# A change to a kernel

A Trainium2 kernel in raw Bass for eight cores. Each change is traced through the code before it is run; then its result is given, and at the end why.

## The inputs

From the reference program:

~~~python
D_MODEL = 2048
BATCH = 8
SEQ = 2048
DEPTH = 1
M_HEADS = 4
M_DH = 256
M_W = M_HEADS * M_DH
CONV_K = 4
CHUNK = 64
A_HEADS = 8
A_NOPE = 128
A_ROPE = 64
A_DV = 128
A_DQK = A_NOPE + A_ROPE
A_W = A_HEADS * A_DV
Q_LORA = 512
KV_LORA = 512
ROPE_THETA = 10000.0
Q_BLOCK = 128
N_MEM = 256
C_HEADS = 4
C_DH = 256
C_W = C_HEADS * C_DH
N_BRANCH = 3
EPS = 1e-6
IN_SPLITS = (2 * M_W, M_W, M_W, M_W, M_HEADS, M_HEADS,
             Q_LORA, KV_LORA, A_ROPE, A_W,
             C_W, C_W,
             N_BRANCH * D_MODEL)
IN_DIM = sum(IN_SPLITS)
kernel_name = "hybrid_mlstm_mla_memory_gated"
def setup_inputs(seed: int = 0) -> dict:
    key = jax.random.key(seed)
    ks = jax.random.split(key, 24)
    f32 = jnp.float32
    def nrm(k, shape, fan_in):
        return jax.random.normal(k, shape, f32) * (fan_in ** -0.5)
    def gain(k, shape):
        return 1.0 + 0.02 * jax.random.normal(k, shape, f32)
    x = jax.random.normal(ks[0], (BATCH, SEQ, D_MODEL), f32)
    mem = jax.random.normal(ks[1], (BATCH, N_MEM, D_MODEL), f32)
    start = jax.random.randint(ks[2], (BATCH, 1), 0, 4096, dtype=jnp.int32)
    positions = start + jnp.arange(SEQ, dtype=jnp.int32)[None, :]
    return {
        "x": x,
        "mem": mem,
        "positions": positions,
        "w_in": nrm(ks[3], (DEPTH, D_MODEL, IN_DIM), D_MODEL),
        "b_igate": 0.1 * jax.random.normal(ks[4], (DEPTH, M_HEADS), f32),
        "b_fgate": 3.0 + 3.0 * jax.random.uniform(ks[5], (DEPTH, M_HEADS), f32),
        "conv_w": nrm(ks[6], (DEPTH, CONV_K, 2 * M_W), CONV_K),
        "conv_b": 0.02 * jax.random.normal(ks[7], (DEPTH, 2 * M_W), f32),
        "mh_norm": gain(ks[8], (DEPTH, M_W)),
        "cq_norm": gain(ks[9], (DEPTH, Q_LORA)),
        "w_uq": nrm(ks[10], (DEPTH, Q_LORA, A_HEADS * A_DQK), Q_LORA),
        "ckv_norm": gain(ks[11], (DEPTH, KV_LORA)),
        "w_ukv": nrm(ks[12], (DEPTH, KV_LORA, A_HEADS * (A_NOPE + A_DV)), KV_LORA),
        "mem_norm": gain(ks[13], (DEPTH, D_MODEL)),
        "w_mem_kv": nrm(ks[14], (DEPTH, D_MODEL, 2 * C_W), D_MODEL),
        "w_br_m": nrm(ks[15], (DEPTH, M_W, D_MODEL), M_W),
        "w_br_a": nrm(ks[16], (DEPTH, A_W, D_MODEL), A_W),
        "w_br_c": nrm(ks[17], (DEPTH, C_W, D_MODEL), C_W),
        "w_out": nrm(ks[18], (DEPTH, D_MODEL, D_MODEL), D_MODEL),
        "norm": gain(ks[19], (DEPTH, D_MODEL)),
        "final_norm": gain(ks[20], (D_MODEL,)),
    }
~~~

## The kernel

This version passes the check below. Parts that the changes do not touch are left out, as marked.

~~~python
import math
import contextlib
import numpy as np
import concourse.bass as bass
import concourse.mybir as mybir
from concourse.bass_utils import run_bass_kernel_spmd
F32 = mybir.dt.float32
BF16 = mybir.dt.bfloat16
I32 = mybir.dt.int32
AF = mybir.ActivationFunctionType
ALU = mybir.AluOpType
S = 2048
D = 2048
NT = 16
# ... lines 15 to 26 left out
    def up(self, *key):
        self.n += 1
        self.val[key] = self.n
        return self.sem, 1
    def at(self, *key):
        return self.sem, self.known.get(key, 0)
# ... lines 33 to 39 left out
    def up(self, *key):
        i = self.n % len(self.sems)
        self.n += 1
        self.count[i] += 16
        self.val[key] = (i, self.count[i])
        return self.sems[i], 16
    def at(self, *key):
        i, v = self.known.get(key, (0, 0))
        return self.sems[i], v
# ... lines 49 to 51 left out
    def wait_ge(self, sem, v):
        if v > self.met.get(id(sem), 0):
            self.met[id(sem)] = v
            self.e.wait_ge(sem, v)
class Place:
    def __init__(self, name, i):
        self.name, self.i, self.gone = name, i, None
    def take(self, *gives_up):
        was, self.gone = self.gone, gives_up
        return was
class Plan:
    LAG = 12
    def __init__(self):
        self.steps, self.tick, self.late, self.drip = [], 0, [], []
    def do(self, *step):
        self.steps.append(step)
    def pe(self, n, *step):
        self.tick += n
        while self.late and self.late[0][0] <= self.tick:
            self.steps.append(self.late.pop(0)[1])
        while self.drip and self.drip[0][0] <= self.tick:
            self.drip.pop(0)[1]()
        self.steps.append(step)
    def store(self, place, step, lag=LAG):
        due = self.tick + lag
        i = len(self.late)
        while i and self.late[i - 1][0] > due:
            i -= 1
        self.late.insert(i, (due, step, place))
    def settle(self, place):
        for i in range(len(self.late), 0, -1):
            if self.late[i - 1][2] is place:
                for _ in range(i):
                    self.steps.append(self.late.pop(0)[1])
                return
# ... lines 87 to 95 left out
def mix(a, b, total_a, total_b):
    done_a = done_b = 0.0
    live_a = live_b = True
    while live_a or live_b:
        if live_a and (not live_b or done_a / total_a <= done_b / total_b):
            c = next(a, None)
            if c is None:
                live_a = False
                continue
            done_a += c
        else:
            c = next(b, None)
            if c is None:
                live_b = False
                continue
            done_b += c
        yield c
def run(g):
    return sum(g)
def rotate(lst):
    state = [0]
    def nxt():
        v = lst[state[0] % len(lst)]
        state[0] += 1
        return v
    return nxt
class Unit:
    def __init__(self, no, form, w, src, KC, at, bank, gone, c0=0, M=128, n=512):
        self.no, self.form, self.w, self.src, self.KC, self.at = no, form, w, src, KC, at
        self.bank, self.gone, self.c0, self.M, self.n = bank.i, gone, c0, M, n
I_V, I_QK, I_MEM = 0, 2, 3
I_OZ = (10, 13, 15, 18)
I_KI, I_CQ, I_UQ = 11, 12, (16, 17, 14)
I_CKV, I_UK, I_CQC, I_UV, I_AZ, I_CZ = 19, (20, 22), (24, 26), (23, 25), (21, 27), (28, 29)
# ... lines 130 to 136 stand in the diff
XO_FORMER = {4: 2, 5: 3, 6: 1, 7: 0}
MLA = [(h, qb, kt) for h in range(8) for qb in range(4) for kt in range(4 * qb + 4)]
# ... lines 139 to 142 left out
        self.P, self.n, self.got, self.left, self.final = P, 0, set(), {}, {}
# ... lines 144 to 169 left out
def make_plan():
    P = Plan()
    W = Weights(P)
    units = []
    banks = [Place("bank", i) for i in range(8)]
    busy = set()
    stored = {}
    need = {}
    def places(name, n):
        return [Place(name, i) for i in range(n)]
    def bankset(*idx):
        return rotate([banks[i] for i in idx])
    all8 = bankset(*range(8))
    def new_unit(form, w, src, KC, at, bank, gives_up, c0=0, M=128, n=512):
        u = Unit(len(units), form, w, src, KC, at, bank, bank.take(*gives_up), c0, M, n)
        units.append(u)
        W.final[w] = u.no
        return u
    def unit(form, w, src, KC, at, bank, gives_up, then, c0=0, M=128, n=512, mid=None):
# ... lines 189 to 198 left out
    def store(group, place, *step, lag=Plan.LAG):
        P.store(place, ("store", group) + step, lag)
        stored[group] = stored.get(group, 0) + 1
    def full(group, n):
        if stored.get(group, 0) != n:
            raise RuntimeError("a load of %s stands before its stores" % (group,))
        if any(s[1][1] == group for s in P.late):
            P.flush()
# ... lines 207 to 209 left out
        for half in range(2):
# ... lines 211 to 214 left out
        slot = v16()
# ... lines 216 to 226 left out
    W.n = 1
# ... lines 228 to 231 left out
        bank = all8()
        gone = bank.take("gspread", n)
        P.pe(1, "gspread", n, bank.i, gone)
    P.do("xin", 2)
    for tt in range(3, 5):
# ... lines 237 to 246 left out
    for tt in range(18):
# ... lines 248 to 315 left out
        for tt in range(NT):
# ... lines 317 to 327 left out
        gone = ob.take("stored", "KRT", 0, 0)
        for tb in range(4):
# ... lines 330 to 334 left out
    def lat_stream(name, iw, bank, tbank, ahead=1):
        W.use(iw, ahead)
        late, scales = [], []
        for tt in range(NT):
# ... lines 339 to 373 left out
        was, was2 = b.take("gate_b"), b2.take("gate_g")
# ... lines 375 to 403 left out
        bank = bankset(4, 5, 6, 7)
# ... lines 405 to 426 left out
    d2_banks = bankset(0, 1)
# ... lines 428 to 511 left out
    def gate_block(name, iw, blk, bank):
        W.use(iw)
        for tt in range(NT):
            def ev(u):
                t32, o = t32s(), t16s()
                P.settle(o)
                P.do("gate_out", name, blk, tt, u, t32.i, t32.take("gate_out", name, blk, tt),
                     o.i, o.take("stored", name, blk, tt))
                store((name, blk), o, tt, o.i)
            yield from unit("tm", iw, "h", 16, tt, bank(), ("gate_out", name, blk, tt), ev)
# ... lines 522 to 678 left out
    def light():
        for c in mlstm():
            yield 3.53 * c
        yield from mla()
# ... lines 683 to 748 stand in the diff
            for i in range(2):
                full(("ACC", 2 * p + i), 2)
            s = accs[p % 2]
            P.do("acc_load", p, s.i, s.take(*(("merged", 0, p, 1, 0) if p < 7 else ("last_merged", 0, 1, 0))))
# ... lines 753 to 822 stand in the diff
            if p == 7:
# ... lines 824 to 836 left out
        def at(u, *step):
            hooks.setdefault(u, []).append(step)
# ... lines 839 to 858 left out
        for u, (n4, t8, ends, last) in enumerate(order):
# ... lines 860 to 885 left out
def emit(steps, final, known):
    nc = bass.Bass("TRN2", target_bir_lowering=False)
    def din(name, shape, dt=F32):
        return nc.dram_tensor(name, list(shape), dt, kind="ExternalInput").ap()
    def dscr(name, shape, dt=BF16):
        return nc.dram_tensor(name, list(shape), dt, kind="Internal").ap()
# ... lines 892 to 932 left out
    ACC_d = dscr("ACC", [16, 128, 1024], F32)
# ... lines 934 to 943 left out
    def past(gone):
        if gone is None:
            return unit_done.sem, 0
        return sigs[gone[0]].at(*gone[1:])
    turned, spread, unit_done, lat_turned, gate_pe = (signal(n) for n in ("turned", "spread", "unit_done", "lat_turned", "gate_pe"))
    ml_a, ml_c, ml_f, ml_j = (signal(n) for n in ("ml_a", "ml_c", "ml_f", "ml_j"))
    scored, pv, ha_turned = (signal(n) for n in ("scored", "pv", "ha_turned"))
    cr_scored, cr_pv, hc_turned = (signal(n) for n in ("cr_scored", "cr_pv", "hc_turned"))
    gate_m, branch_d = (signal(n) for n in ("gate_m", "branch_d"))
# ... lines 953 to 957 left out
    exp_, cr_exp, hcT_, sg_, xo_sq, snap = (signal(n) for n in ("exp", "cr_exp", "hcT", "sg", "xo_sq", "snap"))
# ... lines 959 to 966 left out
    o_, xo_, xo_fin = (signal(n) for n in ("o", "xo", "xo_fin"))
    csum, sform, tform, last_merged = (signal(n) for n in ("csum", "sform", "tform", "last_merged"))
    halves, rstd_x, vm_ones, lat_rstd, qr_sum, neg, mv_ones, ml_mask, qeb_, ml_pow = (
        signal(n) for n in ("halves", "rstd_x", "vm_ones", "lat_rstd", "qr_sum", "neg", "mv_ones", "ml_mask", "qeb", "ml_pow"))
    added, merged, rstd_o = (signal(n) for n in ("added", "merged", "rstd_o"))
    wt = landing("wt", 12)
    stored = landing("stored", 16)
    loaded = landing("loaded", 16)
    pe, act, dve, pool, sp = (Queue(e) for e in (nc.tensor, nc.scalar, nc.vector, nc.gpsimd, nc.sync))
# ... lines 976 to 982 left out
    def tiles(name, shape, dt, *ats):
        return [tile("%s%d" % (name, i), shape, dt, at) for i, at in enumerate(ats)]
    bk = [es.enter_context(nc.psum_tensor("bk%d" % i, [128, 512], F32)) for i in range(8)]
# ... lines 986 to 995 left out
    hT = tiles("hT", [128, 16, 1024], BF16, 2592, 35360)
# ... lines 997 to 1021 left out
    mm = tile("mm", [128, 512], F32, 156736)
# ... lines 1023 to 1068 left out
    Pc = tiles("Pc", [128, 512], BF16, *(64032 + 1024 * i for i in range(4)))
    hct = tiles("hct", [128, 256], BF16, *(100960 + 512 * i for i in range(4)))
# ... lines 1071 to 1085 stand in the diff
            16: 123488, 17: 76384, 18: A, 19: B, 20: 133792, 21: A, 22: 171008, 23: 133792, 24: B, 25: 171008, 26: A, 27: B, 28: A, 29: B}
    w_was = {3: 0, 4: 1, 5: 2, 6: 3, 7: 4, 8: 5, 9: 6, 10: 7, 12: 9, 13: 8, 14: 11, 15: 10, 18: 12, 19: 15, 21: 18, 22: 13, 23: 20,
# ... lines 1088 to 1093 left out
    for i in range(2):
        w_src[I_UK[i]], w_src[I_UV[i]] = wUK_d[i], wUV_d[i]
        w_src[I_AZ[i]], w_src[I_CQC[i]], w_src[I_CZ[i]] = wA_d[12 + i], wA_d[14 + i], wA_d[16 + i]
    wt_t = {i: tile("w%d" % i, [128] + list(w_src[i].shape[1:]), BF16, w_at[i]) for i in range(N_W)}
    def rows(ap, n=1024):
        return ap.rearrange("p k n -> p (k n)").rearrange("p (a b) -> p a b", b=n)
    def pe_program():
# ... lines 1101 to 1110 stand in the diff
            t0, n = (u.at * 512, u.n) if u.form == "fm" else (u.at * 128, 128)
            if u.src == "h":
                x = hT[t0 // 1024][:, kc, t0 % 1024:t0 % 1024 + n]
            elif u.src == "mem":
                x = memnT[:, kc, t0:t0 + n]
# ... lines 1116 to 1118 left out
        for step in steps:
# ... lines 1120 to 1126 left out
            elif kind == "turn":
                tt, half, b, gone = a
# ... lines 1129 to 1131 left out
                for k in range(8):
                    kk = half * 8 + k
                    ins = t.transpose(out=b16(b)[:, k, :], in_=xb[tt % 3][:, kk * 128:(kk + 1) * 128], identity=identb[:])
                ins.then_inc(*turned.up(tt, half))
            elif kind == "mm":
                u, k0, k1 = a
                if k0 == 0:
                    pe.wait_ge(*past(u.gone))
                    if u.form in ("fm", "tm"):
                        if u.src in ("h", "mem"):
                            t0, n = (u.at * 512, u.n) if u.form == "fm" else (u.at * 128, 128)
                            first = t0 // 128 + (NT if u.src == "mem" else 0)
                            for tt in range(first, first + n // 128):
                                pe.wait_ge(*hT_act.at(tt))
                                pe.wait_ge(*hT_dve.at(tt))
                        else:
# ... lines 1148 to 1158 stand in the diff
                b, M, n = bk[u.bank], u.M, 512 if u.form != "fm" else u.n
                for kc in range(k0, k1):
                    if u.form in ("fm", "tm"):
                        pe.wait_ge(*wt.at("w", u.w, kc * 4 // u.KC if u.w in BIG else 0))
                    elif u.form == "out":
                        pe.wait_ge(*wt.at("wo", u.src, u.w, kc // 4))
                    l, m = operands(u, kc)
                    ins = t.matmul(b[0:M, 0:n], lhsT=l, rhs=m, start=(kc == 0), stop=(kc == u.KC - 1))
# ... lines 1167 to 1210 stand in the diff
            elif kind == "lat_turn":
                name, tt, slot, b, gone = a
                pe.wait_ge(*past(gone))
                pe.wait_ge(*lat_scale.at(name, tt))
                for k in range(4):
                    ins = t.transpose(out=b16(b)[:, k, :], in_=t16[slot][:, k * 128:(k + 1) * 128], identity=identb[:])
                ins.then_inc(*lat_turned.up(name, tt))
            elif kind == "gate_turn":
# ... lines 1219 to 1221 left out
                pe.wait_ge(*loaded.at("identf"))
                for tt in range(NT):
                    ins = t.transpose(out=bk[b][:, tt * 8:(tt + 1) * 8], in_=gif[0:8, tt * 128:(tt + 1) * 128], identity=identf[0:8, 0:8])
# ... lines 1225 to 1355 left out
    def act_program():
        e = nc.scalar
        squares = []
        for step in steps:
# ... lines 1360 to 1504 left out
            elif kind == "gate_out":
                name, blk, tt, u, t, gone, _, _ = a
# ... lines 1507 to 1509 left out
            elif kind == "scores":
                n, b, _, p, gone = a
# ... lines 1512 to 1516 left out
                act.wait_ge(*stored.at("HM", 1, 14))
                e.activation(out=Pa[p][:, 0:cols], in_=bk[b][:, 0:cols], func=AF.Exp, scale=1.0 / math.sqrt(192.0)).then_inc(*exp_.up(n))
            elif kind == "cr_scores":
                si, mt, b, _, p, gone = a
                act.wait_ge(*cr_scored.at(si, mt))
                act.wait_ge(*past(gone))
                act.wait_ge(*unit_done.at(final[I_CZ[1]]))
                e.activation(out=Pc[p][:], in_=bk[b][:, 0:512], func=AF.Exp, scale=1.0 / 16).then_inc(*cr_exp.up(si, mt))
            elif kind == "cr_turn":
                si, q4, _, b, _, o, gone = a
# ... lines 1527 to 1542 stand in the diff
                act.wait_ge(*csum.at(n, "%d%d" % (i + 1, j + 1)))
                e.activation(out=q_t[q][:], in_=q_t[q][:], func=AF.Tanh, scale=0.5).then_inc(*sg_.up(n, i, j))
            elif kind == "xo":
# ... lines 1546 to 1549 left out
                else:
                    act.wait_ge(*unit_done.at(final[I_CZ[1]]))
# ... lines 1552 to 1558 left out
    def dve_program():
        e = nc.vector
        def stt_(out, in0, scalar, in1, op0, op1):
            return e.scalar_tensor_tensor(out=out, in0=in0, scalar=scalar, in1=in1, op0=op0, op1=op1)
        for step in steps:
# ... lines 1564 to 1566 left out
            elif kind == "gspread":
                n, b, _ = a
# ... lines 1569 to 1790 left out
            elif kind == "ha":
# ... lines 1792 to 1801 left out
                stt_(hat[o][:], bk[2 + qt % 4][:, 0:128], stB[sc][:, 0:1], az[h % 2][:, qt, :], ALU.mult, ALU.mult).then_inc(*ha_.up(h, qt))
            elif kind == "ha_turn":
                h, qb, _, b, _, o, gone = a
                dve.wait_ge(*ha_turned.at(h, qb))
# ... lines 1806 to 1808 left out
            elif kind == "hc":
# ... lines 1810 to 1812 left out
                dve.wait_ge(*gate_out.at("CZ", 1, 15))
                e.reciprocal(out=stC[sc][:, 0:1], in_=bk[2 + q4][:, 256:257]).then_inc(*hc_inv.up(si, q4))
                dve.wait_ge(*hc_inv.at(si, q4))
# ... lines 1816 to 1881 stand in the diff
                dve.wait_ge(*past(gone))
                e.tensor_tensor(out=q_t[out][:], in0=bk[b][:, 0:512], in1=q_t[q][:], op=ALU.add).then_inc(*csum.up(n, name))
            elif kind == "ow":
                n, (i, j), q, b, s, gone = a
                dve.wait_ge(*sg_.at(n, i, j))
                dve.wait_ge(*branch_d.at(n, i, j))
# ... lines 1888 to 1892 left out
                stt_(dst, q_t[q][:], 1.0, bk[b][:, 0:512], ALU.add, ALU.mult).then_inc(*o_.up(n, i, j))
# ... lines 1894 to 1923 left out
    def pool_program():
# ... lines 1925 to 1934 left out
        for step in steps:
# ... lines 1936 to 2026 left out
            elif kind == "gp_load":
# ... lines 2028 to 2033 left out
                _, p, b = GP_SEQ[n]
                fetch(rows(wgp[n % 2][:, k, :]), rows(wGP_d[3 * p + b][:, k, :]), "gp", n, piece)
            elif kind == "added":
# ... lines 2037 to 2040 left out
                if th == 0:
                    pool.wait_ge(*loaded.at("acc", p, i))
                else:
                    pool.wait_ge(*o_.at(n - 1, i, j))
                e.tensor_tensor(out=acc[s][:, i, cols], in0=acc[s][:, i, cols], in1=q_t[q][:], op=ALU.add).then_inc(*added.up(th, p, i, j))
            elif kind == "merged":
                n, (i, j), q, s = a
                th, p, b = GP_SEQ[n]
                if p == 7:
                    continue
                cols = slice(j * 512, (j + 1) * 512)
                pool.wait_ge(*o_.at(n, i, j))
                pool.wait_ge(*added.at(th, p, i, j))
# ... lines 2054 to 2059 stand in the diff
            elif kind == "wo_load":
                th, n4, q = a
# ... lines 2062 to 2067 stand in the diff
                    pool.wait_ge(*branch_d.at(22 if th == 0 else 46, 1, 0))
                elif n4 == 2:
                    pool.wait_ge(*gate_m.at(23 if th == 0 else 47, "M5"))
                else:
                    pool.wait_ge(*branch_d.at(23 if th == 0 else 47, 1, 0))
                k = slice(4 * q, 4 * q + 4)
                fetch(rows(wos[n4][:, k, :]), rows(wOUT_d[n4][:, k, :]), "wo", th, n4, q)
            elif kind == "finish":
                th, t8, _ = a
# ... lines 2077 to 2079 left out
                e.tensor_tensor(out=sc[:, 2:4], in0=sc[:, 4:6], in1=sc[:, 6:8], op=ALU.add).then_inc(*rstd_o.up(th, t8, 0))
# ... lines 2081 to 2084 left out
    def sp_program():
# ... lines 2086 to 2089 left out
        def store(dst, src, *key):
            sp.wait_ge(*stored.oldest())
            e.dma_start(out=dst, in_=src).then_inc(*stored.up(*key))
        def landed(*keys):
            for key in keys:
                sp.wait_ge(*stored.at(*key))
        for step in steps:
# ... lines 2097 to 2137 left out
            elif kind == "store":
# ... lines 2139 to 2159 left out
                elif name == "QRT":
                    g, two, hh, slot = rest
                    sp.wait_ge(*qr_sum.at(g, 3, two))
                    store(QRv[two][4 * g + hh], ob[slot][hh * 32:(hh + 1) * 32, :], "QRT", g, two, hh)
                elif name in ("QNT", "KNT", "CQT"):
                    r, tb, slot = rest
# ... lines 2166 to 2176 left out
                elif name == "HM":
                    gg, = rest
                    h0, g = 2 * (gg // 8), gg % 8
# ... lines 2180 to 2182 left out
                elif name == "HA":
                    half, (h, slot) = group[1], rest
                    sp.wait_ge(*haT_.at(h, 2 * half + 1))
                    store(HAT_d[h * 128:(h + 1) * 128, half * 1024:(half + 1) * 1024], haT[slot][:], "HA", half, h)
                elif name == "HC":
                    si, slot = rest
                    h, qb = CROSS[si]
# ... lines 2190 to 2198 stand in the diff
                tc_, cols = slice(g * 256, (g + 1) * 256), slice(h0 * 256, (h0 + 2) * 256)
                if gg < 2:
                    sp.wait_ge(*unit_done.at(final[I_UQ[1]]))
                    sp.wait_ge(*qr_mul.at(1, 3, 3))
                    landed(*(("QRT", 1, two, hh) for two in range(2) for hh in range(4)), ("BH",))
# ... lines 2204 to 2261 left out
            elif kind == "hb_load":
                b, th = a
                if b == 0:
                    landed(*(("HM", th, gg) for gg in range(16) if gg % 8 // 4 == th))
                elif b == 1:
                    landed(*(("HA", th, h) for h in range(8)))
# ... lines 2268 to 2274 stand in the diff
                    sp.wait_ge(*hc_.at(15, 3))
                    sp.wait_ge(*pv.at(len(MLA) - 1))
                else:
                    sp.wait_ge(*unit_done.at(final["out", 0, (0, 1, 3)[b]]))
                src = (HMT_d, HAT_d, HCT_d)[b]
                load(hbs[3 if (b, th) == (0, 0) else b][:], src[:, th * 1024:(th + 1) * 1024].rearrange("(k p) t -> p k t", p=128), "hb", b, th)
            elif kind == "gfin_load":
                th, = a
                sp.wait_ge(*gate_m.at(23 if th == 0 else 47, "M4"))
                load(gfin[:], gf_d, "gfin", th)
            elif kind == "acc_load":
# ... lines 2286 to 2292 stand in the diff
            elif kind == "xo_load":
                th, t8 = a
# ... lines 2295 to 2301 stand in the diff
                        landed(("out", 0, 7, 0))
                r0 = (th * 8 + t8) * 128
                load(xo[XO_SLOT[t8]][:], x_d[r0:r0 + 128, :], "xo", th, t8)
            elif kind == "h0_load":
                q, = a
                landed(("HT",))
                sp.wait_ge(*gate_m.at(23, "M4"))
# ... lines 2309 to 2325 left out
def build():
    steps, final = make_plan()
    _, known = emit(steps, final, {})
# ... lines 2329 to 2367 left out
    gp = []
# ... lines 2369 to 2416 left out
~~~

## The check

Each version is built for the chip and then run in the instruction-level simulator with its race detector on. The run must end, and the outputs must be finite and agree with the reference within bounds. A version can fail by a data race, a semaphore race, a deadlock, NaN or inf, wrong values, a read of memory that it has not written, or a refusal by the build. The simulator fills memory that was never written with NaN and refuses most reads of bytes that still belong to an earlier tile.

## Change 1, to the kernel above

~~~diff
--- before.py
+++ after.py
@@ -130,7 +130,7 @@
 N_W = 30
 BIG = (0, 1, 2, 3, 4, 5, 6, 7, 8, 9, 10, 12, 13, 15, 18, 19, 21, 24, 26, 27, 28, 29)
 GP_SEQ = [(0, p, 0) for p in range(8)] + [(0, p, b) for p in range(8) for b in (1, 2)] + [(1, p, b) for p in range(8) for b in range(3)]
-N_LATE = 3
+N_LATE = 2
 N_GP = len(GP_SEQ)
 XO_SLOT = (0, 1, 2, 3, 2, 3, 1, 0)
 XO_OLD = {0: 7, 1: 6, 2: 4, 3: 5}
@@ -683,66 +683,124 @@
     def dense():
         yield from beside_mlstm()
         yield from beside_attention()
-    sgs, tm4 = [Place("q", i) for i in range(2)], [Place("q", i) for i in range(2, 6)]
-    sg_next = rotate(sgs)
-    tm_next = rotate(tm4)
+    qs = places("q", 6)
+    q_next = rotate(qs)
     accs = places("acc", 2)
     def fetch_gp(n, piece, *gone):
         P.do("gp_load", n, piece, gone or None)
-    def first_share(cs, bank):
-        for c in cs:
-            ends = []
-            for tb in range(2):
-                bk = bank()
-                gb = Unit(len(units), "gate", c, "h0", 16, tb, bk, bk.take("sg", c, tb))
-                units.append(gb)
-                for k in range(0, 16, 4):
-                    P.pe(4, "mm", gb, k, k + 4)
-                    yield 4
-                if tb == 1 and c // 2 + 2 < N_GP:
-                    fetch_gp(c // 2 + 2, c % 2, "unit_done", gb.no)
-                sg = sg_next()
-                P.do("sg", c, tb, gb, sg.i, sg.take("o", c, tb))
-                bk = bank()
-                rb = Unit(len(units), "branch", c, 0, 8, tb, bk, bk.take("o", c, tb))
-                units.append(rb)
-                W.final["rb", c], W.final["gate", c] = rb.no, gb.no
-                P.pe(4, "mm", rb, 0, 4)
+    def seven(n, bank, q, gone, outs, finish, between=None):
+        def product(name, *gives_up):
+            bk = bank()
+            for k, was in ((0, bk.take(*gives_up)), (4, None)):
+                P.pe(4, "wino", n, name, k, bk.i, was)
                 yield 4
-                P.pe(4, "mm", rb, 4, 8)
-                t = tm_next()
-                P.settle(t)
-                P.do("o", c, tb, rb, sg.i, t.i, t.take("stored", "ACC", c, tb))
-                store(("ACC", c), t, tb, t.i)
+            return bk.i
+        def total(name, b, src, ij=None):
+            kind, out, was = outs[ij] if ij else ("q", src, None)
+            P.do("csum", n, name, b, src, kind, out, was)
+        m = yield from product("M1", "snap", n)
+        P.do("snap", n, m, q[0], gone[0])
+        m = yield from product("M2", "csum", n, "11")
+        total("11", m, q[0], (0, 0))
+        finish((0, 0))
+        m = yield from product("M6", "csum", n, "u2")
+        total("u2", m, q[0])
+        m = yield from product("M5", "csum", n, "u4")
+        P.do("csum", n, "u4", m, q[0], "q", q[1], gone[1])
+        m = yield from product("M7", "csum", n, "u3")
+        total("22", m, q[1], (1, 1))
+        total("u3", m, q[0])
+        finish((1, 1))
+        if between:
+            yield from between()
+        m = yield from product("M3", "csum", n, "12")
+        total("12", m, q[1], (0, 1))
+        finish((0, 1))
+        yield 0
+        m = yield from product("M4", "csum", n, "21")
+        total("21", m, q[0], (1, 0))
+        finish((1, 0))
+    def block(n, bank, q_next):
+        th, p, b = GP_SEQ[n]
+        more = n + 2 < N_GP and n not in (22, 23)
+        first = n < 8
+        s = accs[p % 2]
+        direct = th == 1 and b == 0
+        def used(i, j):
+            if first:
+                return "stored", "ACC", 2 * p + i, j
+            if direct:
+                return "o", n, i, j
+            if b == 2 and p == 7:
+                return "last_merged", th, i, j
+            return ("added" if b == 1 else "merged"), th, p, i, j
+        tile, was = {}, {}
+        for ij in ((1, 0), (0, 0), (0, 1), (1, 1)):
+            t = q_next()
+            P.settle(t)
+            tile[ij], was[ij] = t, t.take(*used(*ij))
+        q, gone = (tile[1, 0].i, tile[0, 1].i), (was[1, 0], was[0, 1])
+        outs = {(0, 0): ("q", tile[0, 0].i, was[0, 0]), (1, 1): ("q", tile[1, 1].i, was[1, 1]),
+                (0, 1): ("q", q[1], None), (1, 0): ("q", q[0], None)}
+        acc_gone = s.take(*(("merged", 1, p, 1, 0) if p < 7 else ("last_merged", 1, 1, 0))) if direct else None
+        def branch(ij):
+            bk = bank()
+            for k, gone in ((0, bk.take("o", n, *ij)), (4, None)):
+                P.pe(4, "branch", n, ij, k, bk.i, gone)
                 yield 4
-            if c % 2 == 1:
-                fetch_gp(c // 2 + 2, 2, "unit_done", rb.no)
+            t = tile[ij]
+            P.do("ow", n, ij, t.i, bk.i, s.i if direct else None, acc_gone)
+            if first:
+                store(("ACC", 2 * p + ij[0]), t, n, ij, t.i)
+            elif b == 1:
+                P.do("added", n, ij, t.i, s.i)
+            elif b == 2:
+                P.do("merged", n, ij, t.i, s.i)
+        for c in seven(n, bank, q, gone, outs, lambda ij: P.do("sgw", n, ij, tile[ij].i), lambda: branch((0, 0))):
+            if c:
+                yield c
+                continue
+            if more:
+                fetch_gp(n + 2, 0, "gate_m", n, "M3")
+            if n + 1 not in (24, N_GP):
+                P.do("sform", n + 1)
+        if more:
+            fetch_gp(n + 2, 1, "gate_m", n, "M4")
+        for ij in ((0, 1), (1, 1), (1, 0)):
+            yield from branch(ij)
+        if more:
+            fetch_gp(n + 2, 2, "branch_d", n, 1, 0)
     def beside_attention():
         yield from gate_block("AZ", I_AZ[1], 1, d2_banks)
         yield from gate_block("CZ", I_CZ[0], 0, d2_banks)
-        full(("HM", 0), 8)
-        P.do("hb_load", 0, 0)
         for n in range(2):
             for piece in range(3):
                 fetch_gp(n, piece)
-        yield from gate_block("CZ", I_CZ[1], 1, d2_banks)
+        n = 0
+        for c in gate_block("CZ", I_CZ[1], 1, d2_banks):
+            yield c
+            n += c
+            if n in (128, 160):
+                P.do("tform", 0, "T1" if n == 128 else "T2")
+            elif n == 224:
+                P.do("sform", 0)
         cz_done.append(True)
-        yield from first_share(range(16 - N_LATE), d2_banks)
-    run(mix(dense(), light(), 1792 + 768 + 48 * (16 - N_LATE), 168 * 3.53 + 384 + 119))
+        P.do("tform", 0, "T3")
+        P.do("tform", 0, "T4")
+        full(("CZ", 1), 16)
+        full(("HM", 0), 8)
+        P.do("hb_load", 0, 0)
+        for n in range(8 - N_LATE):
+            yield from block(n, d2_banks, q_next)
+    run(mix(dense(), light(), 1792 + 768 + 88 * (8 - N_LATE), 168 * 3.53 + 384 + 119))
     P.flush()
     full(("HA", 0), 8)
     full(("HC", 0), 8)
     P.do("hb_load", 1, 0)
     P.do("hb_load", 2, 0)
-    for i in range(3):
-        P.do("tform", 0, ("T1", "T2", "T4")[i])
-    late = first_share(range(16 - N_LATE, 16), all8)
-    run(late)
-    P.do("tform", 0, "T3")
-    P.do("sform", 8)
-    qs = sgs + tm4
-    q_next = rotate(qs)
-    for t in tm4:
+    for n in range(8 - N_LATE, 8):
+        run(block(n, all8, q_next))
+    for t in qs:
         P.settle(t)
     def load_acc(p):
         if p < 8:
@@ -753,70 +811,12 @@
     load_acc(0)
     load_acc(1)
     late_out = []
-    def block(n):
-        th, p, b = GP_SEQ[n]
-        more = n + 2 < (24 if th == 0 else N_GP)
-        s = accs[p % 2]
-        direct = th == 1 and b == 0
-        last_use = "o" if direct else "added" if b == 1 else "merged"
-        tile, gone = {}, {}
-        for ij in ((0, 0), (1, 0), (1, 1), (0, 1)):
-            q = q_next()
-            tile[ij] = q.i
-            key = (n,) + ij if direct else (th, p) + ij
-            gone[ij] = q.take("last_merged", th, *ij) if last_use == "merged" and p == 7 else q.take(last_use, *key)
-        acc_gone = s.take(*(("merged", 1, p, 1, 0) if p < 7 else ("last_merged", 1, 1, 0))) if direct else None
-        def branch(ij):
-            bk = all8()
-            was = bk.take("o", n, *ij)
-            P.pe(4, "branch", n, ij, 0, bk.i, was)
-            P.pe(4, "branch", n, ij, 4, bk.i, None)
-            P.do("ow", n, ij, tile[ij], bk.i, s.i if direct else None, acc_gone)
-            if b == 1:
-                P.do("added", n, ij, tile[ij], s.i)
-            elif b == 2:
-                P.do("merged", n, ij, tile[ij], s.i)
-        def product(name, *gives_up):
-            bk = all8()
-            P.pe(8, "wino", n, name, bk.i, bk.take(*gives_up))
-            return bk.i
-        m = product("M1", "snap", n)
-        P.do("snap", n, m, tile[0, 0], gone[0, 0])
-        m2 = product("M2", "csum", n, "11")
-        m = product("M6", "csum", n, "u2")
-        P.do("csum", n, "u2", m, tile[0, 0], tile[1, 0], gone[1, 0])
-        P.do("csum", n, "11", m2, tile[0, 0], tile[0, 0], None)
-        P.do("sgw", n, (0, 0), tile[0, 0])
-        m = product("M5", "csum", n, "u4")
-        P.do("csum", n, "u4", m, tile[1, 0], tile[0, 1], gone[0, 1])
-        m = product("M7", "csum", n, "u3")
-        P.do("csum", n, "22", m, tile[0, 1], tile[1, 1], gone[1, 1])
-        P.do("csum", n, "u3", m, tile[1, 0], tile[1, 0], None)
-        P.do("sgw", n, (1, 1), tile[1, 1])
-        branch((0, 0))
-        m = product("M3", "csum", n, "12")
-        P.do("csum", n, "12", m, tile[0, 1], tile[0, 1], None)
-        P.do("sgw", n, (0, 1), tile[0, 1])
-        if more:
-            fetch_gp(n + 2, 0, "gate_m", n, "M3")
-        if n + 1 not in (24, N_GP):
-            P.do("sform", n + 1)
-        m = product("M4", "csum", n, "21")
-        P.do("csum", n, "21", m, tile[1, 0], tile[1, 0], None)
-        P.do("sgw", n, (1, 0), tile[1, 0])
-        if more:
-            fetch_gp(n + 2, 1, "gate_m", n, "M4")
-        branch((0, 1))
-        branch((1, 1))
-        branch((1, 0))
-        if more:
-            fetch_gp(n + 2, 2, "branch_d", n, 1, 0)
-        if th == 0 and b == 2:
-            load_acc(p + 2)
     for th in range(2):
         for n in (range(8, 24) if th == 0 else range(24, 48)):
             _, p, b = GP_SEQ[n]
-            block(n)
+            run(block(n, all8, q_next))
+            if th == 0 and b == 2:
+                load_acc(p + 2)
             if th == 0 and p == 4 and b == 1:
                 for i in range(4):
                     P.later(56 * i + 1, lambda i=i: P.do("wo_load", 0, 0, i))
@@ -1071,15 +1071,15 @@
     stC = tiles("stC", [128, 8], F32, *(103008 + 32 * i for i in range(4)))
     wgp = tiles("wgp", [128, 48, 128], BF16, 154624, 166912)
     q_t = tiles("q", [128, 512], F32, *(35360 + 2048 * i for i in range(6)))
-    acc = tiles("acc", [128, 2, 1024], F32, 47648, 203776)
-    hbs = tiles("hb", [128, 8, 1024], BF16, 88608, 55840, 72224, 195584)
+    acc = tiles("acc", [128, 2, 1024], F32, 47648, 137760)
+    hbs = tiles("hb", [128, 8, 1024], BF16, 88608, 55840, 72224, 103136)
     mT = tile("mergedT", [128, 16, 1024], BF16, 104992)
-    T1, T2, T4 = tiles("tf", [128, 8, 512], BF16, 137760, 145952, 179200)
+    T1, T2, T4 = tiles("tf", [128, 8, 512], BF16, 195584, 203776, 179200)
     S1, S2, S4 = tiles("sf", [128, 8, 128], BF16, 187392, 189440, 191488)
-    wos = tiles("wo", [128, 16, 512], BF16, 88608, 55840, 137760, 72224)
+    wos = tiles("wo", [128, 16, 512], BF16, 88608, 55840, 195584, 72224)
     gfin = tile("gfin", [128, D], F32, 179200)
     jko = tile("jko", [128, 512], BF16, 193536)
-    xo = tiles("xo", [128, D], F32, 195584, 203776, 35360, 43552)
+    xo = tiles("xo", [128, D], F32, 145952, 137760, 35360, 43552)
     stO = tiles("stO", [128, 8], F32, *(154144 + 32 * i for i in range(4)))
     A, B, C = 195584, 179200, 162816
     w_at = {0: A, 1: B, 2: C, 3: A, 4: B, 5: C, 6: A, 7: B, 8: C, 9: A, 10: B, 11: 158784, 12: A, 13: C, 14: 157696, 15: B,
@@ -1101,10 +1101,6 @@
         t = nc.tensor
         met_h = set()
         def operands(u, kc):
-            if u.form == "gate":
-                return wgp[u.w // 2 % 2][:, 16 * (u.w % 2) + kc, :], hT[0][:, kc, u.at * 512:(u.at + 1) * 512]
-            if u.form == "branch":
-                return wgp[u.w // 2 % 2][:, 32 + 8 * (u.w % 2) + kc, :], hbs[3][:, kc, u.at * 512:(u.at + 1) * 512]
             if u.form == "out":
                 return mT[:, kc, u.at * 128:(u.at + 1) * 128], wos[u.w][:, kc, :]
             w = wt_t[u.w]
@@ -1148,11 +1144,6 @@
                             t0, n = (u.at * 512, 512) if u.form == "fm" else (u.at * 128, 128)
                             for tt in range(t0 // 128, (t0 + n) // 128):
                                 pe.wait_ge(*lat_out.at(u.src, tt))
-                    elif u.form == "gate":
-                        pe.wait_ge(*wt.at("gp", u.w // 2, u.w % 2))
-                    elif u.form == "branch":
-                        pe.wait_ge(*wt.at("gp", u.w // 2, 2))
-                        pe.wait_ge(*loaded.at("hb", 0, 0))
                     else:
                         for c in range(16):
                             pe.wait_ge(*(merged.at(u.src, c // 2, c % 2, u.at // 4) if c < 14 else last_merged.at(u.src, c % 2, u.at // 4)))
@@ -1167,44 +1158,48 @@
                 if k1 == u.KC:
                     ins.then_inc(*unit_done.up(u.no))
             elif kind == "wino":
-                n, name, b, gone = a
-                th, w, h0 = GP_SEQ[n][0], wgp[n % 2], hT[0]
+                n, name, k0, b, gone = a
+                key, w, h0 = GP_SEQ[n][0], wgp[n % 2], hT[0]
+                x11, x12, x21, x22 = (w[:, k:k + 8, :] for k in (0, 8, 16, 24))
+                y11, y12, y21, y22 = (h0[:, k:k + 8, c:c + 512] for k in (0, 8) for c in (0, 512))
                 pe.wait_ge(*past(gone))
                 pe.wait_ge(*wt.at("gp", n, 0))
-                if th == 1:
+                if key == 1:
                     for q in range(8):
                         pe.wait_ge(*loaded.at("h0", q))
                 if name == "M1":
-                    l, m = w[:, 0:8, :], h0[:, 0:8, 0:512]
+                    l, m = x11, y11
                 elif name == "M2":
-                    l, m = w[:, 8:16, :], h0[:, 8:16, 0:512]
+                    l, m = x12, y21
                 elif name == "M6":
                     pe.wait_ge(*sform.at(n, "S2"))
-                    pe.wait_ge(*tform.at(th, "T2"))
+                    pe.wait_ge(*tform.at(key, "T2"))
                     l, m = S2, T2
+                elif name == "M5":
+                    l, m = S1, T1
                 elif name == "M7":
                     pe.wait_ge(*sform.at(n, "S3"))
-                    pe.wait_ge(*tform.at(th, "T3"))
-                    l, m = w[:, 16:24, :], h0[:, 0:8, 512:1024]
-                elif name == "M5":
-                    l, m = S1, T1
+                    pe.wait_ge(*tform.at(key, "T3"))
+                    l, m = x21, y12
                 elif name == "M3":
                     pe.wait_ge(*sform.at(n, "S4"))
-                    l, m = S4, h0[:, 8:16, 512:1024]
+                    l, m = S4, y22
                 else:
-                    pe.wait_ge(*tform.at(th, "T4"))
-                    l, m = w[:, 24:32, :], T4
-                for kc in range(8):
+                    pe.wait_ge(*tform.at(key, "T4"))
+                    l, m = x22, T4
+                for kc in range(k0, k0 + 4):
                     ins = t.matmul(bk[b][:, 0:512], lhsT=l[:, kc, :], rhs=m[:, kc, :], start=(kc == 0), stop=(kc == 7))
-                ins.then_inc(*gate_m.up(n, name))
+                if k0 == 4:
+                    ins.then_inc(*gate_m.up(n, name))
             elif kind == "branch":
                 n, (i, j), k0, b, gone = a
                 th, _, br = GP_SEQ[n]
                 pe.wait_ge(*past(gone))
                 pe.wait_ge(*wt.at("gp", n, 2))
                 pe.wait_ge(*loaded.at("hb", br, th))
+                hb = hbs[3 if n < 8 else br]
                 for kc in range(k0, k0 + 4):
-                    ins = t.matmul(bk[b][:, 0:512], lhsT=wgp[n % 2][:, 32 + 8 * i + kc, :], rhs=hbs[br][:, kc, j * 512:(j + 1) * 512],
+                    ins = t.matmul(bk[b][:, 0:512], lhsT=wgp[n % 2][:, 32 + 8 * i + kc, :], rhs=hb[:, kc, j * 512:(j + 1) * 512],
                                    start=(kc == 0), stop=(kc == 7))
                 if k0 == 4:
                     ins.then_inc(*branch_d.up(n, i, j))
@@ -1527,16 +1522,11 @@
                 act.wait_ge(*hc_turned.at(si, q4))
                 act.wait_ge(*past(gone))
                 e.copy(out=hcT[o][:, 0:2, q4 * 128:(q4 + 1) * 128], in_=b16(b)[:, 0:2, :]).then_inc(*hcT_.up(si, q4))
-            elif kind == "sg":
-                c, tb, u, s, gone = a
-                act.wait_ge(*unit_done.at(u.no))
-                act.wait_ge(*past(gone))
-                act.wait_ge(*unit_done.at(final[I_CZ[1]]))
-                e.activation(out=q_t[s][:], in_=bk[u.bank][:, 0:512], func=AF.Tanh, scale=0.5).then_inc(*sg_.up(c, tb))
             elif kind == "snap":
                 n, b, q, gone = a
                 act.wait_ge(*gate_m.at(n, "M1"))
                 act.wait_ge(*past(gone))
+                act.wait_ge(*unit_done.at(final[I_CZ[1]]))
                 e.copy(out=q_t[q][:], in_=bk[b][:, 0:512]).then_inc(*snap.up(n))
             elif kind == "sgw":
                 n, (i, j), q = a
@@ -1816,66 +1806,56 @@
                 dve.wait_ge(*loaded.at("cz", si))
                 dve.wait_ge(*past(o_gone))
                 stt_(hct[o][:], bk[2 + q4][:, 0:256], stC[sc][:, 0:1], cz[si % 3][:, q4, :], ALU.mult, ALU.mult).then_inc(*hc_.up(si, q4))
-            elif kind == "o":
-                c, tb, u, s, t, gone = a
-                dve.wait_ge(*sg_.at(c, tb))
-                dve.wait_ge(*unit_done.at(u.no))
-                dve.wait_ge(*past(gone))
-                stt_(q_t[t][:], q_t[s][:], 1.0, bk[u.bank][:, 0:512], ALU.add, ALU.mult).then_inc(*o_.up(c, tb))
             elif kind == "tform":
-                th, name = a
+                key, name = a
                 h0 = hT[0]
-                lo0, lo1, hi0, hi1 = h0[:, 0:8, 0:512], h0[:, 0:8, 512:1024], h0[:, 8:16, 0:512], h0[:, 8:16, 512:1024]
-                if th == 0:
-                    dve.wait_ge(*ha_turned.at(7, 3))
-                    for h in (6, 7):
-                        for half in range(2):
-                            dve.wait_ge(*stored.at("HA", half, h))
-                else:
-                    for q in range(8):
-                        dve.wait_ge(*loaded.at("h0", q))
+                y11, y12, y21, y22 = (h0[:, k:k + 8, c:c + 512] for k in (0, 8) for c in (0, 512))
                 if name == "T1":
-                    for tt in range(8):
+                    if key == 0:
+                        dve.wait_ge(*unit_done.at(final[I_CZ[0]]))
+                    else:
+                        dve.wait_ge(*unit_done.at(final["out", 0, 2]))
+                        for q in range(8):
+                            dve.wait_ge(*loaded.at("h0", q))
+                    for tt in range(NT):
                         dve.wait_ge(*hT_act.at(tt))
                         dve.wait_ge(*hT_dve.at(tt))
-                    if th == 1:
-                        dve.wait_ge(*unit_done.at(final["out", 0, 2]))
-                    e.tensor_tensor(out=T1[:], in0=lo1, in1=lo0, op=ALU.subtract).then_inc(*tform.up(th, "T1"))
+                    e.tensor_tensor(out=T1[:], in0=y12, in1=y11, op=ALU.subtract).then_inc(*tform.up(key, "T1"))
                 elif name == "T2":
-                    dve.wait_ge(*tform.at(th, "T1"))
-                    e.tensor_tensor(out=T2[:], in0=hi1, in1=T1[:], op=ALU.subtract).then_inc(*tform.up(th, "T2"))
+                    dve.wait_ge(*tform.at(key, "T1"))
+                    e.tensor_tensor(out=T2[:], in0=y22, in1=T1[:], op=ALU.subtract).then_inc(*tform.up(key, "T2"))
                 elif name == "T3":
-                    dve.wait_ge(*tform.at(th, "T1"))
-                    if th == 0:
-                        dve.wait_ge(*unit_done.at(final["gate", 15]))
-                    e.tensor_tensor(out=lo1, in0=hi1, in1=lo1, op=ALU.subtract).then_inc(*tform.up(th, "T3"))
+                    dve.wait_ge(*tform.at(key, "T1"))
+                    if key == 0:
+                        dve.wait_ge(*unit_done.at(final[I_CZ[1]]))
+                    e.tensor_tensor(out=y12, in0=y22, in1=y12, op=ALU.subtract).then_inc(*tform.up(key, "T3"))
                 else:
-                    dve.wait_ge(*tform.at(th, "T2"))
-                    if th == 0:
-                        dve.wait_ge(*unit_done.at(final[I_CZ[1]]))
-                    else:
+                    dve.wait_ge(*tform.at(key, "T2"))
+                    dve.wait_ge(*unit_done.at(final[I_CZ[1]]))
+                    if key == 1:
                         dve.wait_ge(*xo_fin.at(0, 7, 0))
                         dve.wait_ge(*xo_fin.at(0, 6, 0))
-                    e.tensor_tensor(out=T4[:], in0=hi0, in1=T2[:], op=ALU.subtract).then_inc(*tform.up(th, "T4"))
+                    e.tensor_tensor(out=T4[:], in0=y21, in1=T2[:], op=ALU.subtract).then_inc(*tform.up(key, "T4"))
             elif kind == "sform":
                 n, = a
                 w = wgp[n % 2]
-                x11, x12, x21, x22 = w[:, 0:8, :], w[:, 8:16, :], w[:, 16:24, :], w[:, 24:32, :]
+                x11, x12, x21, x22 = (w[:, k:k + 8, :] for k in (0, 8, 16, 24))
                 dve.wait_ge(*unit_done.at(final[I_CZ[1]]))
                 dve.wait_ge(*wt.at("gp", n, 1))
-                dve.wait_ge(*gate_m.at(n - 1, "M5"))
+                dve.wait_ge(*wt.at("gp", n, 0))
+                before = n - 1
+                dve.wait_ge(*gate_m.at(before, "M5"))
                 e.tensor_tensor(out=S1[:], in0=x21, in1=x22, op=ALU.add).then_inc(*sform.up(n, "S1"))
-                dve.wait_ge(*wt.at("gp", n, 0))
                 dve.wait_ge(*sform.at(n, "S1"))
-                dve.wait_ge(*gate_m.at(n - 1, "M6"))
+                dve.wait_ge(*gate_m.at(before, "M6"))
                 e.tensor_tensor(out=S2[:], in0=S1[:], in1=x11, op=ALU.subtract).then_inc(*sform.up(n, "S2"))
                 e.tensor_tensor(out=x21, in0=x11, in1=x21, op=ALU.subtract).then_inc(*sform.up(n, "S3"))
                 dve.wait_ge(*sform.at(n, "S2"))
-                dve.wait_ge(*gate_m.at(n - 1, "M3"))
+                dve.wait_ge(*gate_m.at(before, "M3"))
                 e.tensor_tensor(out=S4[:], in0=x12, in1=S2[:], op=ALU.subtract).then_inc(*sform.up(n, "S4"))
             elif kind == "csum":
-                n, name, b, q, out, gone = a
-                product, before = {"u2": ("M6", None), "11": ("M2", "u2"), "u4": ("M5", "u2"), "22": ("M7", "u4"),
+                n, name, b, q, _, out, gone = a
+                product, before = {"11": ("M2", None), "u2": ("M6", "11"), "u4": ("M5", "u2"), "22": ("M7", "u4"),
                                    "u3": ("M7", "22"), "12": ("M3", "22"), "21": ("M4", "u3")}[name]
                 dve.wait_ge(*gate_m.at(n, product))
                 dve.wait_ge(*(csum.at(n, before) if before else snap.at(n)))
@@ -2054,6 +2034,7 @@
                 if th == 0:
                     pool.wait_ge(*hc_.at(15, 3))
                     pool.wait_ge(*ha_turned.at(7, 3))
+                    pool.wait_ge(*branch_d.at(7, 1, 0))
                 else:
                     pool.wait_ge(*unit_done.at(final["out", 0]))
                 e.tensor_tensor(out=mT[:, 2 * p + i, cols], in0=acc[s][:, i, cols], in1=q_t[q][:], op=ALU.add).then_inc(*merged.up(th, p, i, j))
@@ -2062,6 +2043,7 @@
                 if n4 == 0 and th == 0:
                     pool.wait_ge(*ha_turned.at(7, 3))
                     pool.wait_ge(*hc_turned.at(15, 3))
+                    pool.wait_ge(*branch_d.at(7, 1, 0))
                 elif n4 == 0:
                     pool.wait_ge(*branch_d.at(45, 1, 0))
                 elif n4 == 1:
@@ -2190,9 +2172,9 @@
                     sp.wait_ge(*hcT_.at(si, 3))
                     store(HCT_d[h * 256:(h + 1) * 256, qb * 512:(qb + 1) * 512].rearrange("(k p) t -> p k t", p=128), hcT[slot][:], "HC", si)
                 elif name == "ACC":
-                    c, (tb, slot) = group[1], rest
-                    sp.wait_ge(*o_.at(c, tb))
-                    store(ACC_d[c][:, tb * 512:(tb + 1) * 512], q_t[slot][:], "ACC", c, tb)
+                    c, (n, (i, j), slot) = group[1], rest
+                    sp.wait_ge(*o_.at(n, i, j))
+                    store(ACC_d[c][:, j * 512:(j + 1) * 512], q_t[slot][:], "ACC", c, j)
             elif kind == "ml_load":
                 gg, = a
                 h0, g, s, t0 = 2 * (gg // 8), gg % 8, gg % 2, 2 * gg - 4
@@ -2268,7 +2250,7 @@
                 else:
                     landed(*(("HC", si) for si in range(16) if CROSS[si][1] // 2 == th))
                 if th == 0 and b == 0:
-                    sp.wait_ge(*unit_done.at(final[I_CZ[0]]))
+                    landed(*(("CZ", 1, tt) for tt in range(NT)))
                 elif th == 0:
                     landed(("HC", 14), ("HC", 15))
                     sp.wait_ge(*cr_pv.at(15, 3))
@@ -2286,7 +2268,8 @@
                 p, s, gone = a
                 sp.wait_ge(*past(gone))
                 sp.wait_ge(*hc_.at(15, 3))
-                sp.wait_ge(*unit_done.at(final["rb", 15]))
+                sp.wait_ge(*ha_turned.at(7, 3))
+                landed(*(("HA", half, h) for h in (6, 7) for half in range(2)))
                 for i in range(2):
                     landed(("ACC", 2 * p + i, 0), ("ACC", 2 * p + i, 1))
                     load(acc[s][:, i, :], ACC_d[2 * p + i], "acc", p, i)
@@ -2295,7 +2278,8 @@
                 if t8 >= 4:
                     landed(("out", th, XO_FORMER[t8], 0))
                 elif t8 == 0 and th == 0:
-                    sp.wait_ge(*unit_done.at(final["rb", 15]))
+                    sp.wait_ge(*ha_turned.at(7, 3))
+                    landed(*(("HA", half, h) for h in (6, 7) for half in range(2)))
                 else:
                     sp.wait_ge(*last_merged.at(th, 1, 0))
                     if th == 1 and t8 == 0:
~~~

### Trace

1. The diff, in order.
 - `N_LATE` goes from 3 to 2 and now counts blocks.
 - `first_share` goes; `seven` and a generator `block` replace it, so blocks 0 to 7 also use the seven-product form. Six `q` slots serve all blocks.
 - `beside_attention`: `tform` T1 and T2 and `sform` 0 are put inside the last CZ gate block, at counts 128, 160 and 224. T3, T4 and `hb_load 0,0` come after it.
 - Addresses: `acc[1]` 137760, `hbs[3]` 103136, T1/T2 195584/203776, `wos[2]` 195584, `xo[0]`/`xo[1]` 145952/137760.
 - PE: "gate" and "branch" units go, "wino" runs in two halves, and "branch" picks `hbs[3]` for n < 8.
 - ACT: "sg" goes; "snap" gains a wait on the last CZ unit.
 - DVE: "o" goes; `tform`, `sform` and `csum` are rewritten.
 - Pool: waits on `branch_d` of block 7. SP: ACC keys, and waits for `hb_load`, `acc_load` and `xo_load`.

2. The algebra. With S1 = x21+x22, S2 = S1-x11, S3 = x11-x21, S4 = x12-S2, T1 = y12-y11, T2 = y22-T1, T3 = y22-y12 and T4 = y21-T2, the code adds M1+M2, then M1+M6, +M5, +M7, +M3 and +M4. C21 is u3 + M4 because T4 has its sign turned. `y11, y12, y21, y22` come out of the comprehension as (0,0), (0,512), (8,0), (8,512), which is right. Closed.

3. The chain inside `seven`. "snap" writes q[0]. "11" reads q[0] into tile (0,0). "u2" rewrites q[0] and waits "11" through `before`. "u4" writes q[1]; "22" reads q[1] into tile (1,1); "u3" rewrites q[0]; "12" and "21" finish in place. With banks 0 and 1 only, M6 needs M1's bank ("snap"), M5 needs M2's ("11"), and M7 needs M6's ("u2"). Each is placed before its user. M7's bank is given up at "u3", the later of its two DVE readers. Closed.

4. ACC stores. `("ACC", 2*p + i)` receives j = 0 and 1, so `full(..., 2)` counts two. SP unpacks `(n, (i, j), slot)`, which matches `store(..., t, n, ij, t.i)`. The slot is given back at `"stored", "ACC", 2*p+i, j`, the key the store raises. Closed.

5. Weight slots. Piece 0 of n+2 waits M3, which waits S4, the last reader of x12. Piece 1 waits M4; M7, the reader of S3 in x21, is earlier on PE, where the Trainium skill says matmuls complete in program order. Piece 2 waits branch (1,0), the last branch. Closed.

6. Addresses.
 - `hbs[3]` is 103136 to 119520, just after `stC` (ends 103136). It overlaps `mT` (from 104992) and `hbs[0]`/`wos[0]` (to 104992). The first `merged` writes and the first `wo_load` both gained `branch_d.at(7, 1, 0)`. Earlier owners there are left out; the load waits for all CZ 1 stores.
 - T1 and T2 fill 195584 to 211968. The weight of CZ[0] (index 28, at A) ends there, and T1 waits for it.
 - T4 and S1 to S4 lie in 179200 to 193536, inside weight 29 at B, which CZ[1] reads to its end. T4 and `sform` wait `unit_done.at(final[I_CZ[1]])`.
 - `q_t` lies in `hT[1]`; the new wait in "snap" covers it. `wos[2]` over T1/T2 waits `gate_m` M5 of block 23, after M6.
 No overlap without an order appears in the printed lines.

7. Do T1 and T2, placed in the middle of the CZ 1 block, wait for something later? T1 waits CZ[0], whose units are all in the PE stream already. T2 waits T1. Neither can hold up the DVE for good. T3 and T4 follow the whole block, so their waits on CZ[1] point backwards too. Closed.

8. Does `sform` 0 point backwards? It is put by `elif n == 224`, and its first wait is `dve.wait_ge(*unit_done.at(final[I_CZ[1]]))`. `W.final[w] = u.no` is overwritten by each new unit, so this is the unit of tt = 15. A "tm" unit of `gate_block` has KC = 16, so a block is 16 x 16 = 256. Count 224 is reached with tt = 0 to 13 issued, and the matmuls of tt = 14 and 15 are still to come. This wait looks forward in the plan.

9. In `at`, the value comes from `known`, gathered in a first emission, so the wait carries the real final value, not 0. The Trainium skill makes the VectorE queue strict FIFO, so every DVE step put after `sform` 0 stands still until PE has finished tt = 15. Does PE need one of those steps first?

10. Banks. `d2_banks` rotates banks 0 and 1. Unit tt = 15 takes the bank of tt = 13, given up at `("gate_out", "CZ", 1, 13)`. ACT's "gate_out" takes the unit and `t` but drops the output slot and its release (`_, _`), so another engine writes the output. A PSUM reader other than ACT has to be DVE, since GpSimd cannot reach PSUM. The DVE lines are left out, but bank and `t32` are both given up at this one signal, which suits a DVE product that reads both.

11. Is `gate_out` of tt = 13 put before or after `sform` 0? The body of `unit` is left out. Every printed generator issues `P.pe`, yields, and puts the evacuation after the yield (`first_share`, `product`, `branch`). In that form the last yield of tt = 13 brings the count to 224, `sform` 0 is put, and only the next resume calls `ev`. Then DVE waits for tt = 15, tt = 15 waits on PE for bank release 13, and that release sits behind `sform` 0: a cycle. Were `ev` called before the last yield, this particular cycle would be absent.

12. A second path. `mix` sets attention work between counts 224 and 256, about 32 x 1096/3088 = 11 units of the light stream. "ha" on DVE frees banks 2 to 5 for the next pv and feeds `ha_turn` on PE. An "ha" put in that window before a PE step that needs it closes the same cycle, whatever step 11 gives. The light lines are left out, so this stays possible. For the cross stream the plan avoids such a forward wait: `cz_done` is set only after the block, and DVE's "hc" waits on `gate_out` of CZ 1, 15.

13. The remaining blocks. `sform` n+1 is put after M3 of block n and its weights are fetched before block n, so it looks backwards. For n + 1 = 24 it is excluded as before. `load_acc(p + 2)` has moved behind `run(block(...))` with the same condition. Closed.

14. Weighing. Layout, algebra and releases hold as far as printed. The one new wait that points forward in program order is `sform` 0 at count 224. It stalls an in-order DVE until a PE unit ends whose bank is likely freed by that same DVE later. No schedule avoids this if `unit` yields before its evacuation. The forecast is a deadlock, with room for a pass should `ev` be put before the last yield and no attention step fall badly.

Verdict before the run: it deadlocks (chance of passing: 35 in 100).

### Result

The version deadlocked.

~~~text
DeadlockException: Deadlock detected!
simulate(): machine quiescent with 5 timeline(s) still parked — deadlock:
  Core 0: PE waits for DVE, DVE waits for PE.
  Core 0: PE is stuck at I-9485 (EventSemaphore, just before kernel.py:1294): haT (Sem174) is 21 and must be >= 22. DVE I-23555 (TensorCopy, kernel.py:1798) would add 1, but comes 10 instructions after I-23545, where DVE is stuck; 10 more instructions would add to it.
  Core 0: DVE is stuck at I-23545 (EventSemaphore, just before kernel.py:1848): unit_done (Sem102) is 415 and must be >= 416. PE I-9520 (Matmult, kernel.py:1157) would add 1, but comes 35 instructions after I-9485, where PE is stuck; 64 more instructions would add to it.
  Core 0: ACT is stuck at I-19335 (EventSemaphore, just before kernel.py:1513): scored (Sem109) is 218 and must be >= 219. PE I-9487 (Matmult, kernel.py:1298) would add 1, but comes 2 instructions after I-9485, where PE is stuck; 101 more instructions would add to it.
  Core 0: PL is stuck at I-27196 (EventSemaphore, just before kernel.py:2000): exp (Sem139) is 218 and must be >= 221. ACT I-19337 (Activation, kernel.py:1513) would add 1, but comes 2 instructions after I-19335, where ACT is stuck; 101 more instructions would add to it.
  Core 0: SP is stuck at I-29695 (EventSemaphore, just before kernel.py:2074): haT (Sem174) is 21 and must be >= 22. DVE I-23555 (TensorCopy, kernel.py:1798) would add 1, but comes 10 instructions after I-23545, where DVE is stuck; 10 more instructions would add to it.
~~~

## Trying a fix

Steps 8 and 12 found it. DVE I-23545 is `sform` 0 wanting `unit_done` 416, the tt = 15 unit (64 "out" units follow); PE I-9485 wants `haT` 22 from DVE I-23555, queued behind it. `sform` 0 must follow the CZ 1 loop.

~~~diff
--- before.py
+++ after.py
@@ -783,7 +783,6 @@
             if n in (128, 160):
                 P.do("tform", 0, "T1" if n == 128 else "T2")
-            elif n == 224:
-                P.do("sform", 0)
         cz_done.append(True)
+        P.do("sform", 0)
         P.do("tform", 0, "T3")
         P.do("tform", 0, "T4")
~~~

All matmuls of CZ 1 now stand in the plan before `sform` 0, so its wait points backwards, as those of T3 and T4 do. It still precedes M6 of block 0, its first reader. `sform` n+1 inside a block also looks backwards, so it stays. The risk is a second fault hidden by the stop: a left-out owner of 103136 to 119520 under `hbs[3]`, or a release in lines not printed. A pass is more likely than not. Chance of passing: 77 in 100.

The patched version passed the check.

The pass confirms that the order of this one step was the fault; the patched version was not run on a chip. The patch cures it: the wait stays and now names planned work. It gives up only the place inside the CZ 1 block. The run does not show whether the bank cycle of step 11 also stood behind the `haT` cycle, since `unit` is left out.

## Why change 1 failed

The deciding rule: an engine's program runs in order, so a step may not wait for work that itself needs a later step of that engine. The Trainium skill calls the VectorE queue strict FIFO. The kernel before the change had the same wait, but put its first `sform` after `run(late)`. A chip would hang too, by the same in-order waits (not run).

The trace in hindsight. The forecast was right. Steps 8, 9 and 12 decided it. Three statements are false or too strong, though the forecast does not fall with them. Step 11 says that every printed generator puts its evacuation after the yield, but the removed `first_share` put `P.do("o", ...)` right after `P.pe(4, "mm", rb, 4, 8)`, with no yield between; so the printed code shows both forms and does not settle which one `unit` has. Step 6 counts S3 among the tiles in 179200 to 193536, but `sform` writes S3 over x21 in `wgp`; only T4, S1, S2 and S4 lie there. Step 5 calls S4 the last reader of x12, but M2 reads x12 as well and no printed wait puts M2 before S4; the release still holds, because M2 precedes M3 on PE.

The link that closed the cycle is the one step 12 left as possible, attention work put behind `sform` 0 and ahead of the last CZ unit; the signal is `haT`, raised by a DVE copy, rather than the "ha" product named there. Steps 11 and 14 put the bank release by `gate_out` first, and the message does not show that link. The patched version no longer has the forward wait, so neither link can close a cycle through it.

To carry over. When a step is moved into the middle of another generator's output, check that every wait it makes names work planned before it; a wait on a block's last unit, put before that unit on an in-order engine, can close a cycle through any interleaved stream.
